# A change to a kernel

A Trainium2 kernel in raw Bass. Each change is traced through the code before it is run; then its result is given, and at the end why.

## The inputs

From the reference program:

~~~python
D_MODEL = 1024
BATCH = 1
SEQ = 256
DEPTH = 4
N_MIXERS = 3
EPS = 1e-6
SB_HEAD_DIM = 64
SB_HEADS = D_MODEL // SB_HEAD_DIM
Q_BLOCK = 128
CHUNK = 128
SG_WIDTH = D_MODEL
SG_GROUPS = 8
SG_HEAD_DIM = SG_WIDTH // SG_GROUPS
SSM_GROUP = 16
SSM_GROUPS = D_MODEL // SSM_GROUP
SSM_STATE = 64
DT_MIN = 1e-3
DT_MAX = 1e-1
D_FF = 2816
CONV_K = 3
N_A = (DEPTH + 2) // 3
N_B = (DEPTH + 1) // 3
N_C = DEPTH // 3
DEPTH_2 = 1
GRID_W = 64
CTX_LEN = 256
ROPE_THETA = 10000.0
V_HEAD_DIM = 128
QK_NOPE_DIM = 128
QK_ROPE_DIM = 64
Q_LORA_RANK = 256
KV_LORA_RANK = 256
MLA_HEADS = D_MODEL // (2 * V_HEAD_DIM)
MLA_WIDTH = MLA_HEADS * V_HEAD_DIM
QK_HEAD_DIM = QK_NOPE_DIM + QK_ROPE_DIM
HGRN_KEY_DIM = 128
HGRN_VAL_DIM = 128
HGRN_HEADS = D_MODEL // (2 * HGRN_VAL_DIM)
HGRN_WIDTH = HGRN_HEADS * HGRN_KEY_DIM
CHUNK_2 = 64
MIX_WIDTH = MLA_WIDTH + HGRN_HEADS * HGRN_VAL_DIM
IN_COLS = sum(IN_SIZES)
D_FF_2 = -(-8 * D_MODEL // (3 * 256)) * 256
_drawn_inputs = setup_inputs
def setup_inputs(seed=0):
    out = dict(first_inputs(seed))
    for name, value in second_inputs(seed + 1).items():
        if name != "x":
            out[name + "_2"] = value
    return out
def setup_inputs(seed=0):
    import zlib
    import numpy as np
    out = dict(_drawn_inputs(seed))
    spreads = {}
    factors = {'sg_norm_g': 2.915,
     'ssm_lam_re': 8.0,
     'ssm_log_dt': 2.725,
     'ssm_b_re': 3.581,
     'ssm_b_im': 3.573,
     'ssm_c_re': 3.613,
     'ssm_c_im': 3.474,
     'ffn_conv_b': 4.426,
     'ctx_2': 4.007,
     'g_norm_mix_2': 3.686,
     'g_norm_ffn_2': 3.736,
     'g_q_norm_2': 8.0,
     'w_uq_2': 2.977,
     'g_kv_norm_2': 8.0,
     'lb_fwd_2': 7.446,
     'lb_bwd_2': 8.0,
     'g_hgrn_norm_2': 8.0}
    for name, (base, spread) in spreads.items():
        noise = np.random.default_rng([zlib.crc32(name.encode()), seed]).standard_normal(out[name].shape)
        drawn = base * np.exp(spread * noise) if base else spread * noise
        out[name] = __import__('jax').numpy.asarray(drawn.astype(out[name].dtype))
    for name, factor in factors.items():
        out[name] = (out[name] * factor).astype(out[name].dtype)
    return out
~~~

## The kernel

This version passes the check below. Parts that the changes do not touch are left out, as marked.

~~~python
from contextlib import ExitStack
import numpy as np
import concourse.bass as bass
from concourse import mybir
F32 = mybir.dt.float32
R32 = mybir.dt.float32r
BF16 = mybir.dt.bfloat16
ALU = mybir.AluOpType
ACT = mybir.ActivationFunctionType
AX = mybir.AxisListType
P = 128
T = 256
D = 1024
KT = D // P
EPS = 1e-6
UNIT = 2048
RING = 3
FF = 2816
FT = FF // P
HEADS = 16
PLAN = [("qkv", 12), ("wo", 4), ("ffn", 33), ("sg", 8), ("wo", 4), ("ffn", 33), ("ssm", 4),
        ("mod", 8), ("glu", 8), ("ffn", 33), ("qkv", 12), ("wo", 4), ("ffn", 33),
        ("in2", 14), ("wo", 4), ("ffn", 33)]
STARTS = [sum(n for _, n in PLAN[:i]) for i in range(len(PLAN) + 1)]
# ... lines 25 to 31 stand in the diff
    for m, n in MODS:
        if s >= m:
            s += n
# ... lines 35 to 40 stand in the diff
    first, second, whole = slice(0, CH // 2), slice(CH // 2, CH), slice(0, CH)
    return ((first, whole), (second, second)) if d == 0 else ((first, first), (second, whole))
def vector_columns():
    at, n = {}, 0
    for name, k in (("norm_g", 4 * 2 * KT), ("final_norm_g", KT), ("sg_norm_g", KT), ("ssm_d", KT),
                    ("conv", 4 * 2 * FT * 4), ("b_mod", 6 * KT), ("g_mix", KT), ("g_ffn", KT),
                    ("g_q", 2), ("g_kv", 2), ("lb_fwd", 8), ("lb_bwd", 8), ("g_on", 1),
                    ("g_final", KT), ("c", 2 * KT), ("eps", 1),
# ... lines 49 to 54 left out
CI, CNU, CNO, CON, CMK, CTR, CRT, CTB, CRO = 0, 128, 256, 384, 512, 640, 768, 832, 896
NCST = 960
QHEADS = 4
NOPE, ROPE = 128, 64
# ... lines 59 to 62 left out
class Tally:
    def __init__(self):
# ... lines 65 to 67 left out
        self.norm = 0
        self.op = 0
        self.up = 0
# ... lines 71 to 73 left out
        self.xn = 0
        self.normed = 0
        self.wide = 0
        self.free = 0
def program(nc, wst, mst, crow, vec, cst, xin, sgw, sgb, sbc, ctxin, ropes, out):
    with ExitStack() as ctx:
# ... lines 80 to 83 left out
        raw = sb("raw", [P, RING, UNIT])
        whi = sb("whi", [P, RING, UNIT], R32)
        wlo = sb("wlo", [P, RING, UNIT], R32)
        XH = sb("XH", [P, KT, 2 * T], R32)
        XL = sb("XL", [P, KT, 2 * T], R32)
        HH = sb("HH", [P, 2, T], R32)
        HL = sb("HL", [P, 2, T], R32)
        XT = sb("XT", [P, KT, T])
        AR = sb("AR", [P, 20480])
        VEC = sb("VEC", [P, NVEC])
        CST = sb("CST", [P, NCST])
# ... lines 95 to 97 left out
        MODV = sb("MODV", [P, 6 * KT, 2])
        MODG = sb("MODG", [P, 2, KT, 2])
        SM = sb("SM", [P, 512])
        PS = ctx.enter_context(nc.psum_tensor("PS", [P, 8, 512], F32))
        def ar(off, *shape):
            n = int(np.prod(shape))
            v = AR[:, off:off + n]
# ... lines 105 to 109 left out
        ident, negU, negones, ones = (CST[:, o:o + P] for o in (CI, CNU, CNO, CON))
        tril = CST[:, CTR:CTR + P]
        rt = CST[:, CRT:CRT + 64]
        def vcol(name, i):
            return VEC[:, VC[name] + i:VC[name] + i + 1]
# ... lines 115 to 120 stand in the diff
        SQ = ar(2048, KT, T)
        CA = ar(4096, 2, 2, T)
        SG = ar(5120, 2, T)
        HID = ar(5632, 2, T)
        RMS = SM[:, 0:T]
        RSTD = SM[:, T:2 * T]
        RSTX = AR[:, 1280:1536]
        B0 = 6144
        XN = ar(B0, KT, T)
        RMSC, RCOL = SM[:, 248:250], SM[:, 250:252]
        QK = ar(B0, 2 * KT, T)
        V = ar(B0 + 4096, 2, D)
# ... lines 133 to 137 left out
        GV = ar(B0, 2, D)
# ... lines 139 to 142 left out
        GJ = ar(B0 + 8192, 2, D)
# ... lines 144 to 181 left out
        CT = ar(8192, KT, T)
# ... lines 183 to 189 left out
        RT = [AR[0:64, MW + 2560:MW + 3584], AR[0:64, 4096:5120]]
        CB = [ar(o, 4, T) for o in (16384, 2048)]
        CA1 = [ar(o, 4, T) for o in (17408, 8192)]
        W1, W2, W3 = AR[:, 3072:4096], AR[:, 4096:5120], AR[:, 18432:19456]
        M64 = VEC[:, VC["conv"]:VC["conv"] + 512]
# ... lines 195 to 204 left out
        names = ["const_in", "vec_in", "x_in", "sg_in", "s5_in", "w_hi", "w_lo", "w_used", "pp_taken",
                 "sq_ready", "norm_sum", "rms_ready", "rstd_ready", "xn_ready", "op_hi", "op_lo", "conv0",
                 "conv1", "silu_ready", "hid_ready", "hh_ready", "hl_ready", "x_in2", "gain_in", "square", "square_sum", "col_sum", "rmsc_ready",
                 "rcol_ready", "diag_ready", "row_sum", "rstd_row", "conv2", "gu_ready", "y_out", "acc_taken", "acc_ready", "setup",
                 "zc_ready", "ex_ready", "ln_ready", "sp_ready", "wb_ready", "sc_ready", "c_ready", "o_ready",
                 "gss_ready", "grms_ready", "grstd_ready", "gvn_ready", "mix_ready", "gs_ready", "gtril",
                 "gy_ready", "glu_sig", "glu_mul", "link", "s5_step", "s5_dt", "s5_den", "s5_bt", "s5_set", "s5_c2", "s5_k0",
# ... lines 212 to 218 stand in the diff
                 "d1_ready", "e1_ready", "e2_ready", "qk_ready", "kwt", "kwt_out", "s0_sum", "s_ready",
                 "at_sum", "kd_sum", "at_out", "kd_out", "su_sum", "h_out", "h_sq", "h_sum", "h_rms", "h_y"]
        S = {n: sem(n) for n in names}
# ... lines 222 to 224 left out
        def _(sp):
# ... lines 226 to 245 left out
            def loads(u0, u1):
                n = (u1 - u0) // RING if not any(u0 <= u + RING < u1 for u in RAW_USED) else 0
                if n > 1:
                    with sp.Fori(0, n) as it:
# ... lines 250 to 254 left out
            def late(n):
                if n < 2:
                    if n == 0:
                        sp.wait_ge(S["col_sum"], 1)
                elif n == 8:
                    sp.wait_ge(S["acc_taken"], 12)
                    sp.wait_ge(S["col_sum"], 7)
                elif n > 9 or n < 8:
                    sp.wait_ge(S["ml_used"], n - 1)
# ... lines 264 to 269 stand in the diff
                + [ATT1 + 7, ATT1 + 15, IN0 + RING, UNITS + 1]
            for a, b in zip(cuts, cuts[1:]):
                if a in (ATT0 + 7, ATT1 + 7):
# ... lines 273 to 281 left out
        def _(act):
            t = Tally()
            def split_hi(s, it=None):
                u, r = unit_of(s), s % RING
                step = 0 if it is None else it
                act.wait_ge(w_loaded[u % RING], 16 * (u // RING + 1) + 16 * step)
                if s >= RING:
                    act.wait_ge(S["w_used"], unit_of(s - RING) + 1 + RING * step)
                act.activation(whi[:, r, :], raw[:, u % RING, :], ACT.Copy).then_inc(S["w_hi"], 1)
            def ahead(u):
                while t.s < limit(u) and t.s <= split_index(u) + 2:
                    split_hi(t.s)
# ... lines 294 to 296 left out
            def squares(ready, src=XT):
                for mp in range(4):
                    ready(mp)
                    act.activation(SQ[:, 2 * mp:2 * mp + 2, :], src[:, 2 * mp:2 * mp + 2, :], ACT.Square)\
                        .then_inc(S["sq_ready"], 1)
            def rms():
                act.wait_ge(S["norm_sum"], t.norm + 1)
# ... lines 304 to 309 stand in the diff
                    act.wait_ge(S["xn_ready"], t.xn + 1)
                    t.xn += 1
                    if shift is None:
                        act.activation(XH[:, k, at:at + T], XN[:, k, :], ACT.Copy).then_inc(S["op_hi"], 1)
                    else:
                        sh = MODV[:, shift[0] + k, shift[1]:shift[1] + 1]
                        act.activation(XH[:, k, at:at + T], XN[:, k, :], ACT.Identity, bias=sh)\
                            .then_inc(S["op_hi"], 1)
                t.op += KT
            def fresh(i, ready):
                for mp in range(4):
                    ready(mp)
                    for k in (2 * mp, 2 * mp + 1):
                        act.activation(XH[:, k, 0:T], XT[:, k, :], ACT.Identity, scale=vcol("norm_g", i * KT + k))\
                            .then_inc(S["op_hi"], 1)
# ... lines 325 to 327 left out
            def scales():
                ahead(t.u)
                act.wait_ge(S["col_sum"], t.free + 1)
# ... lines 331 to 336 stand in the diff
                    act.wait_ge(S["normed"], t.normed + 2 * mp + 2)
                squares(ready)
                t.normed += KT
            def residual(i=None):
# ... lines 341 to 347 left out
                if i is None:
                    squares(ready)
                else:
                    fresh(i, ready)
            def ffn(layer, conv=True, aside=None, tail=None, then=None):
                u0, q0, up0, hid0 = t.u, t.pp, t.up, t.hid
                def up(j, it=None):
                    k = 0 if it is None else it
                    u = u0 + 2 + 3 * (j // 2 - 1) + j % 2 if j >= 2 else u0 + j
                    if conv:
                        act.wait_ge(S["pp_taken"], q0 + j + 1 + 2 * k)
                        for i in range(2):
                            c = VC["conv"] + (layer * FT + j) * 8 + 4 * i
                            w2 = VEC[:, c + 2:c + 3] if it is None else VEC[:, bass.ds(it * 16 + c + 2, 1)]
                            cb = VEC[:, c + 3:c + 4] if it is None else VEC[:, bass.ds(it * 16 + c + 3, 1)]
                            a = act.activation(CA[:, j % 2, i, :], UA[:, j % 2, i, :], ACT.Identity, bias=cb, scale=w2)
                        a.then_inc(S["conv0"], 1)
                        act.wait_ge(S["conv2"], up0 + j + 1 + 2 * k)
                        act.activation(SG[:, j % 2, :], CA[:, j % 2, 1, :], ACT.Silu).then_inc(S["silu_ready"], 1)
                    else:
                        act.wait_ge(S["w_used"], u + 1 + 3 * k)
                        act.activation(SG[:, j % 2, :], PS[:, 4 + (q0 + j) % 2, T:2 * T], ACT.Silu)\
                            .then_inc(S["silu_ready"], 1)
                def hidden(h, it=None):
                    k = 0 if it is None else it
                    act.wait_ge(S["hid_ready"] if conv else S["pp_taken"], (up0 if conv else q0) + 2 * h + 2 + 2 * k)
                    if h > 0:
                        act.wait_ge(S["w_used"], u0 + 2 + 3 * h + 3 * k)
                    act.activation(HH[:, :, :], HID, ACT.Copy).then_inc(S["hh_ready"], 1)
                if conv:
                    scales()
                act.preload_act_table(ACT.Silu)
                for j in range(2):
# ... lines 381 to 396 stand in the diff
                    up(2 * n + j)
                hidden(n)
                split_hi(s1 + 2)
# ... lines 400 to 407 left out
                if then is None:
                    squares(ready)
                else:
                    fresh(then, ready)
                t.u += 1
                t.pp += FT
                t.up += FT
                t.hid += FT // 2
            def silu_row(n):
                act.wait_ge(S["c_in"], 16 * n)
                act.activation(CROW, CROW, ACT.Silu).then_inc(S["c_row"], 1)
            def attention(i):
# ... lines 420 to 426 left out
                act.wait_ge(S["rcol_ready"], t.free)
# ... lines 428 to 438 left out
                n0 = t.att
                for p in range(10):
                    if p < 8:
                        act.wait_ge(S["zc_ready"], n0 + p + 1)
                        act.activation(EX[:, p % 2, :], ZC[:, p % 2, :], ACT.Exp).then_inc(S["ex_ready"], 1)
                        act.wait_ge(S["ex_ready"], n0 + p + 1)
                        act.activation(LN[:, p % 2, :], EX[:, p % 2, :], ACT.Ln, bias=1.0)\
                            .then_inc(S["ln_ready"], 1)
                    if 1 <= p < 9:
                        r = (p - 1) % 3
                        act.wait_ge(S["c_ready"], n0 + p)
                        act.activation(WB[:, (p - 1) % 2, :].rearrange("p (a b) -> p a b", a=2),
                                       PS[:, 2 * r:2 * r + 2, 0:384], ACT.Exp).then_inc(S["wb_ready"], 1)
                    if p >= 2:
                        act.wait_ge(S["o_ready"], n0 + p - 1)
                        act.activation(XH[:, p - 2, T:2 * T], PS[:, 6 + p % 2, 0:T], ACT.Copy)\
                            .then_inc(S["op_hi"], 1)
# ... lines 456 to 458 left out
            def gating(i):
                scales()
                act.wait_ge(S["rcol_ready"], t.free)
# ... lines 462 to 480 left out
                for n in range(4):
                    act.wait_ge(S["gy_ready"], n + 1)
                    act.activation(XH[:, 2 * n:2 * n + 2, T:2 * T], GU[:, 2 * n:2 * n + 2, :], ACT.Copy)\
                        .then_inc(S["op_hi"], 1)
# ... lines 485 to 492 left out
            def sines():
                for i, tab in enumerate((TS, TC)):
                    act.wait_ge(S["s5_angle"], i + 1)
                    act.activation(tab, tab, ACT.Sin, scale=-6.283185).then_inc(S["s5_table"], 1)
                act.activation(SIN1, PH, ACT.Sin, scale=6.283185).then_inc(S["s5_table"], 1)
                act.activation(COS1, COS1, ACT.Sin, scale=-6.283185).then_inc(S["s5_table"], 1)
# ... lines 499 to 505 left out
            def state_space(i):
# ... lines 507 to 519 left out
                for b in range(4):
# ... lines 521 to 524 left out
                    act.activation(XH[:, 2 * b:2 * b + 2, T:2 * T], y, ACT.Copy).then_inc(S["op_hi"], 1)
# ... lines 526 to 539 left out
            def last_mixer():
# ... lines 541 to 585 left out
                def decays(d, part):
                    b, mid = CB[d], GL[d][:, 1]
                    if part == 0:
                        act.wait_ge(S["d1_ready"], d + 1)
                        act.activation(KA[d], mid, ACT.Exp, scale=-1.0).then_inc(S["e1_ready"], 1)
# ... lines 591 to 597 left out
                    if part == 2:
                        act.activation(GL[d][:, 0], GL[d][:, 0], ACT.Exp, scale=-1.0).then_inc(S["e2_ready"], 1)
# ... lines 600 to 622 left out
                scale = float(NOPE + ROPE) ** -0.5
                act.activation(QN, PS[:, 0:2, :].rearrange("p a (b c) -> p (a b) c", b=2), ACT.Copy, scale=scale)\
                    .then_inc(S["q_out"], 1)
                act.activation(QR[0:64], PS[0:64, 2:4, :].rearrange("p a (b c) -> p (a b) c", b=2), ACT.Copy,
                               scale=scale).then_inc(S["q_out"], 1)
# ... lines 628 to 670 left out
                a.then_inc(S["op_hi"], 1)
# ... lines 672 to 676 left out
                for b in range(2):
                    act.wait_ge(S["h_sum"], b + 1)
                    act.activation(W3[:, 512 * b:512 * b + 512], PS[:, 2 + b, :], ACT.Sqrt, bias=vcol("eps", 0),
                                   scale=1.0 / P).then_inc(S["h_rms"], 1)
                for b in range(2):
                    act.wait_ge(S["h_y"], 3 + b)
                    act.activation(XH[:, 4 + 2 * b:6 + 2 * b, 0:T],
                                   W1[:, 512 * b:512 * b + 512].rearrange("p (h t) -> p h t", h=2), ACT.Copy)\
                        .then_inc(S["op_hi"], 1)
                t.op += 3
                residual()
            def landed(mp):
# ... lines 689 to 691 left out
                if mp == 2:
                    split_hi(0)
# ... lines 694 to 696 left out
            act.dma_start(CROW, crow).then_inc(S["c_in"], 16)
# ... lines 698 to 700 left out
            ffn(0, then=2)
# ... lines 702 to 705 left out
            ffn(1, then=4)
            state_space(5)
            ffn(2, then=6)
            act.dma_start(CROW, crow).then_inc(S["c_in"], 16)
# ... lines 710 to 720 stand in the diff
            norm((3 * KT, 0))
            ffn(0, conv=False)
            rms()
        @block.vector
        def _(dve):
            t = Tally()
            def split_lo(s, it=None):
                u, r = unit_of(s), s % RING
                step = 0 if it is None else it
                dve.wait_ge(S["w_hi"], s + 1 + RING * step)
                dve.tensor_tensor(wlo[:, r, :], raw[:, u % RING, :], whi[:, r, :].bitcast(F32), ALU.subtract)\
                    .then_inc(S["w_lo"], 1)
            def ahead(u):
                while t.s < limit(u) and t.s <= split_index(u) + 2:
                    split_lo(t.s)
# ... lines 736 to 738 left out
            def low(dst, src, hi, n):
                dve.wait_ge(S["op_hi"], n)
                dve.tensor_tensor(dst, src, hi.bitcast(F32), ALU.subtract).then_inc(S["op_lo"], 1)
            def rstd():
                dve.wait_ge(S["rms_ready"], t.norm + 1)
                dve.reciprocal(RSTX, RMS).then_inc(S["rstd_ready"], 1)
                dve.wait_ge(S["rstd_ready"], t.norm + 1)
                t.norm += 1
            def norm(g, src=XT, shift=None, at=0):
                rstd()
                for k in range(KT + 1):
                    if k < KT:
                        dve.scalar_tensor_tensor(XN[:, k, :], src[:, k, :], g(k), RSTX,
                                                 ALU.mult, ALU.mult).then_inc(S["xn_ready"], 1)
                    if k >= 1:
                        m = k - 1
                        if shift is None:
                            low(XL[:, m, at:at + T], XN[:, m, :], XH[:, m, at:at + T], t.op + k)
                        else:
                            dve.wait_ge(S["op_hi"], t.op + k)
                            sh = MODV[:, shift[0] + m, shift[1]:shift[1] + 1]
                            dve.scalar_tensor_tensor(XL[:, m, at:at + T], XN[:, m, :], sh,
                                                     XH[:, m, at:at + T].bitcast(F32), ALU.add, ALU.subtract)\
                                .then_inc(S["op_lo"], 1)
                t.op += KT
            def fresh_low(i, k):
                dve.wait_ge(S["op_hi"], t.op + k + 1)
                dve.scalar_tensor_tensor(XL[:, k, 0:T], XT[:, k, :], vcol("norm_g", i * KT + k),
                                         XH[:, k, 0:T].bitcast(F32), ALU.mult, ALU.subtract).then_inc(S["op_lo"], 1)
            def scales():
                ahead(t.u)
                dve.wait_ge(S["rmsc_ready"], t.free + 1)
                dve.reciprocal(RCOL, RMSC).then_inc(S["rcol_ready"], 1)
                dve.wait_ge(S["rcol_ready"], t.free + 1)
# ... lines 773 to 782 stand in the diff
                                         RSTD.unsqueeze(1).broadcast_to([P, 2, T]), ALU.mult, ALU.mult)\
                    .then_inc(S["pp_taken"], 1)
                t.u += 1
                t.pp += 1
            def norm_stream(name):
                rstd()
                for k in range(KT):
                    dve.scalar_tensor_tensor(XT[:, k, :], XT[:, k, :], vcol(name, k), RSTX, ALU.mult, ALU.mult)\
# ... lines 791 to 794 left out
            def modulated(n, bank):
                dve.wait_ge(S["mod_sum"], n + 1)
                dve.tensor_tensor(MODV[:, 16 * n:16 * n + 16, :].rearrange("p (q c) r -> p q c r", c=4),
# ... lines 798 to 801 left out
            def modulated_gain(i):
                r = 1 if i else 2
                sc = MODV[:, (3 * i + 1) * KT:(3 * i + 2) * KT, 0:r]
                name = ("g_mix", "g_ffn")[i]
# ... lines 806 to 813 stand in the diff
                    w = ML[n % 2][:, j * D:(j + 1) * D]
# ... lines 815 to 825 stand in the diff
                ahead(t.u - 1)
                for mp in range(4):
                    used(t.u)
# ... lines 829 to 837 left out
            def ffn(layer, conv=True, aside=None, then=None):
                u0, q0, up0, hid0 = t.u, t.pp, t.up, t.hid
                def take(j, it=None):
                    k = 0 if it is None else it
                    u = u0 + 2 + 3 * (j // 2 - 1) + j % 2 if j >= 2 else u0 + j
                    bank = PS[:, 4 + (q0 + j) % 2, :].rearrange("p (a b) -> p a b", a=2)
                    dve.wait_ge(S["w_used"], u + 1 + 3 * k)
                    dve.tensor_tensor(UA[:, j % 2], bank, RSTD.unsqueeze(1).broadcast_to([P, 2, T]), ALU.mult)\
                        .then_inc(S["pp_taken"], 1)
                def up(j, it=None):
                    k = 0 if it is None else it
                    bank = PS[:, 4 + (q0 + j) % 2, :].rearrange("p (a b) -> p a b", a=2)
                    if conv:
                        dve.wait_ge(S["conv0"], up0 + j + 1 + 2 * k)
                        for back in (1, 2):
                            for i in range(2):
                                c = VC["conv"] + (layer * FT + j) * 8 + 4 * i + 2 - back
                                w = VEC[:, c:c + 1] if it is None else VEC[:, bass.ds(it * 16 + c, 1)]
                                y = CA[:, j % 2, i, back:T]
                                ins = dve.scalar_tensor_tensor(y, UA[:, j % 2, i, 0:T - back], w, y, ALU.mult, ALU.add)
                            if back == 1:
                                ins.then_inc(S["conv1"], 1)
                                dve.wait_ge(S["conv1"], up0 + j + 1 + 2 * k)
                            else:
                                ins.then_inc(S["conv2"], 1)
                        dve.wait_ge(S["silu_ready"], up0 + j + 1 + 2 * k)
                        dve.tensor_tensor(HID[:, j % 2, :], CA[:, j % 2, 0, :], SG[:, j % 2, :], ALU.mult)\
                            .then_inc(S["hid_ready"], 1)
                    else:
                        if j >= 2 and j % 2 == 0:
                            dve.wait_ge(S["hl_ready"], hid0 + j // 2 + k)
                        dve.wait_ge(S["silu_ready"], up0 + j + 1 + 2 * k)
                        dve.tensor_tensor(HID[:, j % 2, :], bank[:, 0, :], SG[:, j % 2, :], ALU.mult)\
                            .then_inc(S["pp_taken"], 1)
                def hidden(h, it=None):
                    k = 0 if it is None else it
                    dve.wait_ge(S["hh_ready"], hid0 + h + 1 + k)
                    dve.tensor_tensor(HL[:, :, :], HID, HH[:, :, :].bitcast(F32), ALU.subtract)\
                        .then_inc(S["hl_ready"], 1)
                if conv:
                    scales()
                for j in range(2):
                    if conv:
                        take(j)
# ... lines 882 to 899 stand in the diff
                        take(2 * n + j)
                    split_lo(s1 + j)
                    up(2 * n + j)
                hidden(n)
                split_lo(s1 + 2)
# ... lines 905 to 907 left out
                for mp in range(4):
# ... lines 909 to 912 left out
                    if conv:
                        x = XT[:, 2 * mp:2 * mp + 2, :]
                        ins = dve.tensor_tensor(x, PS[:, mp, :].rearrange("p (a b) -> p a b", a=2), x, ALU.add)
                    else:
                        for m in (2 * mp, 2 * mp + 1):
                            ins = dve.scalar_tensor_tensor(XT[:, m, :], PS[:, mp, (m % 2) * T:(m % 2 + 1) * T],
                                                           MODV[:, 5 * KT + m, 0:1], XT[:, m, :],
                                                           ALU.mult, ALU.add)
                    ins.then_inc(S["acc_taken"], 1)
                    if then is not None:
                        for k in (2 * mp, 2 * mp + 1):
                            fresh_low(then, k)
                if then is not None:
# ... lines 926 to 930 left out
                t.up += FT
                t.hid += FT // 2
            def attention(i):
                scales()
                late = 0 if i == 1 else 8
# ... lines 936 to 941 stand in the diff
                    ahead(t.u)
                    late_rows(late + 4 + n)
                    t.u += 1
                    t.pp += 1
                if late:
                    late_sums()
                n0 = t.att
                for p in range(10):
                    r = p % 3
                    if p < 8:
                        dve.wait_ge(S["sc_ready"], n0 + p + 1)
# ... lines 953 to 955 left out
                        dve.wait_ge(S["ln_ready"], n0 + p + 1)
# ... lines 957 to 959 left out
                    if p >= 2:
                        low(XL[:, p - 2, T:2 * T], PS[:, 6 + p % 2, 0:T], XH[:, p - 2, T:2 * T], t.op + p - 1)
# ... lines 962 to 964 left out
            def angles(n):
                big = 12582912.0
                if n == 0:
# ... lines 968 to 971 left out
                    link(dve.tensor_scalar(NN, NN, big, None, ALU.subtract))
                    link(dve.tensor_tensor(PH, PH, NN, ALU.subtract))
                    link(dve.tensor_scalar(COS1, PH, 0.25, None, ALU.add))
                    link(dve.tensor_scalar(NN, COS1, big, None, ALU.add))
                    link(dve.scalar_tensor_tensor(COS1, NN, big, COS1, ALU.subtract, ALU.subtract))
# ... lines 977 to 990 left out
            def gating(i):
# ... lines 992 to 1005 left out
                dve.reciprocal(SM[:, 4:6], SM[:, 2:4]).then_inc(S["grstd_ready"], 1)
# ... lines 1007 to 1036 left out
            def link(ins):
                links[0] += 1
                ins.then_inc(S["link"], 1)
                dve.wait_ge(S["link"], links[0])
            def state_space(i):
# ... lines 1042 to 1058 left out
                def products(s):
# ... lines 1060 to 1072 left out
                    dve.tensor_tensor(wk[2], wk[2], wk[3], ALU.subtract).then_inc(S["v_ready"], 1)
                    dve.wait_ge(S["v_ready"], s + 1)
                def scans(s):
# ... lines 1076 to 1097 left out
                    if c == 0:
                        dve.wait_ge(S["jump_parts"], qd + 1)
                        dve.tensor_tensor(JRE[:, c8], JA[:, c8], JB[:, c8], ALU.subtract).then_inc(S["jump"], 1)
# ... lines 1101 to 1142 left out
            def last_mixer():
# ... lines 1144 to 1146 left out
                dve.tensor_tensor(LBD[:, :, :, 1], raw_lb[:, :, :, 1], LBM, ALU.subtract).then_inc(S["lb_d"], 1)
# ... lines 1148 to 1155 left out
                for i, (c, r, g) in enumerate(((CKV, RC, "g_kv"), (CQ, RQ, "g_q"))):
# ... lines 1157 to 1159 left out
                    dve.reciprocal(r, r).then_inc(S["crinv"], 1)
# ... lines 1161 to 1185 left out
                def context_sums(d, part):
# ... lines 1187 to 1199 left out
                    if part == 1:
                        dve.tensor_tensor(RS[d], RS[d], GL[d][:, 1], ALU.subtract).then_inc(S["scan_r"], 1)
# ... lines 1202 to 1329 left out
                dve.wait_ge(S["op_hi"], t.op + 1)
                for k in range(4):
                    ins = dve.tensor_tensor(XL[:, k, 0:T], QN[:, k, :], XH[:, k, 0:T].bitcast(F32), ALU.subtract)
                ins.then_inc(S["op_lo"], 1)
# ... lines 1334 to 1346 left out
                for b in range(2):
                    dve.wait_ge(S["h_y"], 3 + b)
                    low(XL[:, 4 + 2 * b:6 + 2 * b, 0:T],
                        W1[:, 512 * b:512 * b + 512].rearrange("p (h t) -> p h t", h=2),
                        XH[:, 4 + 2 * b:6 + 2 * b, 0:T], t.op + 2 + b)
                t.op += 3
                for mp in range(4):
                    ahead(t.u)
                    used(t.u)
                    for m in (2 * mp, 2 * mp + 1):
                        b = PS[:, 4 + t.pp % 2, (m % 2) * T:(m % 2 + 1) * T]
                        ins = dve.scalar_tensor_tensor(XT[:, m, :], b, MODV[:, 2 * KT + m, 0:1], XT[:, m, :],
# ... lines 1359 to 1364 left out
            dve.tensor_copy(IDB[:, :], ident).then_inc(S["setup"], 1)
            dve.tensor_copy(MKB[:, :], CST[:, CMK:CMK + P]).then_inc(S["setup"], 1)
            dve.wait_ge(S["gain_in"], 16)
            for k in range(KT):
                if k == 4:
                    split_lo(0)
# ... lines 1371 to 1378 left out
            dve.reciprocal(DEN, DEN).then_inc(S["s5_den"], 1)
            attention(1)
            ffn(0, then=2)
            gating(3)
            ffn(1, then=4)
# ... lines 1384 to 1393 stand in the diff
            norm(mod_gain(1, 0), XT, (3 * KT, 0))
            ffn(0, conv=False)
            norm_stream("g_final")
        @block.tensor
        def _(pe):
# ... lines 1399 to 1406 left out
            def x(k, a=0, b=T):
                return XH[:, k, a:b], XL[:, k, a:b]
# ... lines 1409 to 1416 left out
            def modulation_turned(n, bank):
                pe.wait_ge(S["mod_rows"], n + 1)
                rows = ident.rearrange("p (q r) -> p q r", r=32)[:, :, 0:2]
# ... lines 1420 to 1428 left out
            def operand(first, k, per=1):
                if first and k % per == 0:
                    pe.wait_ge(S["op_lo"], t.op + k // per + 1)
# ... lines 1432 to 1456 left out
            def scale_sums(unit, m, k):
                if (unit, m, k) == (0, 1, 3):
                    pe.wait_ge(S["square_sum"], t.free + 1)
                    for c in range(2):
                        for i in range(2):
                            mm = pe.matmul(PS[:, 6, c:c + 1], SQ[:, i, c * P:(c + 1) * P], ones[:, 0:1],
                                           start=(i == 0), stop=(i == 1))
                    mm.then_inc(S["col_sum"], 1)
                if (unit, m, k) == (1, 0, 3):
                    pe.wait_ge(S["diag_ready"], t.free + 1)
                    for c in range(2):
                        mm = pe.matmul(PS[:, 6, T + c * P:T + (c + 1) * P], ones, DG[:, c * P:(c + 1) * P],
# ... lines 1469 to 1474 stand in the diff
                    mm = pe.matmul(PS[:, 6, 0:T], ones, SQ[:, k, :], start=(k == 0), stop=(k == KT - 1))
                if mp == 3:
                    mm.then_inc(S["norm_sum"], 1)
                    t.norm += 1
# ... lines 1479 to 1482 left out
            def ffn(aside=None, free=True, then=True):
                u0, q0, hid0 = t.u, t.pp, t.hid
                def up(j, it=None):
                    k = 0 if it is None else it
                    u = u0 + 2 + 3 * (j // 2 - 1) + j % 2 if j >= 2 else u0 + j
                    if q0 + j >= 2:
                        pe.wait_ge(S["pp_taken"], q0 + j - 1 + 2 * k)
                    pe.wait_ge(S["w_lo"], split_index(u) + 1 + 3 * k)
                    slot = split_index(u) % RING
                    for m in range(2):
                        for kt in range(KT):
                            operand(it is None and j == 0 and m == 0, kt)
                            mm = product(PS[:, 4 + (q0 + j) % 2, m * T:(m + 1) * T],
                                         w(slot, kt * 256 + m * P, kt * 256 + m * P + P),
                                         x(kt), kt == 0, kt == KT - 1)
                            if free and it is None:
                                scale_sums(j, m, kt)
                    mm.then_inc(S["w_used"], 1)
# ... lines 1501 to 1538 left out
            def attention():
# ... lines 1540 to 1545 left out
                n0 = t.att
                kw = dict(skip_group_check=True)
                for p in range(10):
                    if p < 8:
                        r = p % 3
                        if p >= 3:
                            pe.wait_ge(S["wb_ready"], n0 + p - 2)
# ... lines 1553 to 1563 left out
                    if 1 <= p < 9:
                        r = (p - 1) % 3
                        pe.wait_ge(S["sp_ready"], n0 + p)
# ... lines 1567 to 1573 left out
                    if p >= 2:
                        h = p - 2
                        pe.wait_ge(S["wb_ready"], n0 + h + 1)
                        if h >= 2:
                            pe.wait_ge(S["op_lo"], t.op + h - 1)
# ... lines 1579 to 1605 left out
            def last_mixer():
# ... lines 1607 to 1613 left out
                def unit(kind, first=False):
# ... lines 1615 to 1800 left out
                pe.wait_ge(S["op_lo"], t.op + 1)
                for part in range(2):
                    for n in range(2):
# ... lines 1804 to 1807 left out
                        for k in range(4 * part, 4 * part + 4):
                            if part and n == 0 and k % 2 == 0:
                                pe.wait_ge(S["op_lo"], t.op + k // 2)
# ... lines 1811 to 1844 left out
            def state_space():
# ... lines 1846 to 1869 left out
                def outputs(s):
# ... lines 1871 to 1886 left out
                    for kk in range(2):
                        for i, (cm, cn, x5) in enumerate(((CRE, C2RE, 0), (CRE, C2RE, 2), (CIM, C2IM, 1), (CIM, C2IM, 3))):
# ... lines 1889 to 1912 left out
            ffn()
            gating()
            ffn()
# ... lines 1916 to 1926 stand in the diff
            ffn(free=False, then=False)
        @block.gpsimd
        def _(pool):
            links = [0]
            def link(ins):
                links[0] += 1
                ins.then_inc(S["s5_step"], 1)
                pool.wait_ge(S["s5_step"], links[0])
            def discretize():
# ... lines 1936 to 1957 left out
                link(pool.memset(AR[:, B0 + 8192:B0 + 10240], 0.0))
# ... lines 1959 to 2040 left out
            for s in range(8):
                (c, qd), wk = step5(s), W5[s % 2]
                tc, ts = (AR[:, B0 + o + 512 * qd:B0 + o + 512 * qd + 512] for o in (12288, 10240))
# ... lines 2044 to 2048 left out
def unit_pairs(w, pairs=None):
    k, n = w.shape
    return w.reshape(k // P, P, n // 256, 256).transpose(2, 1, 0, 3).reshape(n // 256, P, -1)
def unit_ffn(w_a, w_g, w_down):
    both = np.stack([w_a.reshape(D, FT, P), w_g.reshape(D, FT, P)], axis=2).reshape(D, FT * 2 * P)
    up, down = unit_pairs(both), w_down.reshape(FT // 2, 2, P, D).transpose(0, 2, 1, 3).reshape(FT // 2, P, -1)
    order = [up[0:2]]
    for h in range(1, FT // 2):
        order += [up[2 * h:2 * h + 2], down[h - 1:h]]
    return np.concatenate(order + [down[-1:]])
def fm(v):
    return v.reshape(-1, P).T
def kernel(**inputs):
    import numpy as _np
# ... lines 2063 to 2065 left out
    a = {k: _np.asarray(v) for k, v in inputs.items()}
    ffn = [unit_ffn(a["ffn_w_up"][i][:, :FF], a["ffn_w_up"][i][:, FF:], a["ffn_w_down"][i]) for i in range(4)]
    glu = _np.stack([a["ssm_w_glu"][0][:, :D].reshape(D, KT, P), a["ssm_w_glu"][0][:, D:].reshape(D, KT, P)],
                    axis=2).reshape(D, 2 * D)
    sg = a["sg_w_in"][0]
# ... lines 2071 to 2076 stand in the diff
              unit_pairs(a["sb_w_qkv"][1]), unit_pairs(a["sb_w_o"][1]), ffn[3]]
    win, wuq, wukv = a["w_in_2"][0], a["w_uq_2"][0], a["w_ukv_2"][0]
    col = lambda i, n: unit_pairs(win[:, i:i + n])
    rows = lambda w: w.reshape(-1, P, w.shape[1]).transpose(1, 0, 2).reshape(P, -1)
    uq = wuq.reshape(256, 4, 192)
    uq = _np.concatenate([uq[:, :, :NOPE].reshape(256, -1), uq[:, :, NOPE:].reshape(256, -1)], axis=1)
    ukv = wukv.reshape(256, 4, 2, P).transpose(0, 2, 1, 3).reshape(256, D)
    stream += [col(256, 256), col(0, 256), col(2112, 512), col(2624, 512),
               _np.concatenate([rows(win[:, 512:576]), rows(uq)], axis=1)[None], rows(ukv)[None],
               col(576, 512), col(1600, 512), col(1088, 512),
               unit_pairs(a["w_out_2"][0]), unit_ffn(a["w_up_2"][0], a["w_gate_2"][0], a["w_down_2"][0])]
    stream.append(_np.zeros((1, P, UNIT), _np.float32))
    stream = _np.concatenate(stream)
    cw, cb = a["ffn_conv_w"], a["ffn_conv_b"]
    taps = _np.concatenate([cw, cb[:, None]], axis=1).reshape(4, 4, 2, FT, P)
    taps = taps.transpose(4, 0, 3, 2, 1).reshape(P, -1)
    lb = lambda v: v.reshape(2, 4, P).transpose(2, 1, 0).reshape(P, 8)
    pairs = lambda v: v.reshape(32, P).T
    vec = _np.concatenate([
        fm(a["norm_g"].reshape(-1)), fm(a["final_norm_g"]), fm(a["sg_norm_g"][0]), fm(a["ssm_d"][0]), taps,
# ... lines 2097 to 2099 left out
        _np.stack([fm(a["c_2"][0]), fm(a["c_ctx_2"])], axis=2).reshape(P, 2 * KT),
        _np.full((P, 1), EPS, _np.float32),
        pairs(a["ssm_lam_re"][0].reshape(-1)), pairs(a["ssm_lam_im"][0].reshape(-1)),
        pairs(_np.repeat(a["ssm_log_dt"][0], 64))], axis=1)
    assert vec.shape[1] == NVEC
    i = _np.arange(P)
    swap = _np.zeros((P, 64))
    for m in range(64):
        swap[m + 16 if m % 32 < 16 else m - 16, m] = -1.0 if m % 32 < 16 else 1.0
    inv = (1.0 / 10000.0 ** (_np.arange(0, 32, 2, dtype=_np.float32) / 32)).astype(_np.float32)
    row, colm = _np.arange(T) // 64, _np.arange(T) % 64
# ... lines 2111 to 2139 left out
~~~

## The check

Each version is built for the chip and then run in the instruction-level simulator with its race detector on. The run must end, and the outputs must be finite and agree with the reference within bounds. A version can fail by a data race, a semaphore race, a deadlock, NaN or inf, wrong values, a read of memory that it has not written, or a refusal by the build. The simulator fills memory that was never written with NaN and refuses most reads of bytes that still belong to an earlier tile. The race detector takes semaphore waits and drains, with what follows from them, as order. Queue order serves between TensorE's matmuls and transposes, except in the row-tile case below; on another engine it does not order a compute instruction's write after an earlier compute instruction's read, whatever the distance. It also counts as data races, when nothing orders them, two engines on one PSUM bank and 32-partition quadrant, reads included; two matmuls from different row tiles of one tiling mode into one bank and quadrant; and two Pool instructions in which different Q7 cores both read or both write the same 16 partitions, the cores being counted from each operand's start partition. A wait on an engine's compute instruction covers its earlier compute instructions. Most reads of SBUF or PSUM bytes last written under another tensor's name are refused, padding included.

## Change 1, to the kernel above

~~~diff
--- before.py
+++ after.py
@@ -25,7 +25,7 @@
 UNITS = STARTS[-1]
 MODS = (STARTS[7], 8),
 ATT0, ATT1 = STARTS[0], STARTS[10]
-LATE = tuple(range(8, 16)) + tuple(range(8))
+LATE = tuple(range(8, 16)) + (16,) + tuple(range(8))
 def split_index(u):
     return u - sum(min(max(u - m, 0), n) for m, n in MODS)
 def unit_of(s):
@@ -35,6 +35,8 @@
     return s
 def is_mod(u):
     return any(m <= u < m + n for m, n in MODS)
+def parts(n, cut):
+    return [(i, min(i + 2, n)) for i in range(0, n, 2)] if cut else [(0, n)]
 def step5(s):
     return s % 2, s // 2
 def quarters(d):
@@ -115,6 +117,7 @@
         SCP = SM[:, 256:512].rearrange("p (k s) -> p k s", s=32)
         MROW = AR[:, 2048:2560]
         CROW = AR[:, 0:D]
+        CSS, CRMS, CINV = (AR[:, 1840 + 2 * i:1842 + 2 * i] for i in range(3))
         ML = AR[:, 2048:4096], AR[:, 4096:6144]
         UA = ar(0, 2, 2, T)
         DG = AR[:, 1024:1280]
@@ -212,7 +215,7 @@
                  "s5_angle", "s5_table", "s5_xb", "s5_turned", "s5_b", "bu_ready", "bu_mult",
                  "v_ready", "scan_ready", "rot_ready", "x5_ready", "jump", "jump_parts", "y5_ready", "y5_sum",
                  "gelu5", "silu_c", "scp_nil", "mod_rows", "mod_sum", "mod_vec", "ctx_in", "mod_gain",
-                 "c_in", "c_row", "ml_in0", "ml_in1", "ml_used",
+                 "c_in", "c_row", "ctx_rms", "ctx_inv", "ctx_diag", "ctx_row", "ml_in0", "ml_in1", "ml_used",
                  "normed", "wide_taken", "csq", "csum", "crms", "crinv", "cnormed", "kv_part", "q_out", "rot",
                  "roped", "mla_s", "mla_mx", "mla_p", "mla_pn", "mla_t", "mla_pt", "mla_o", "mla_om", "lb_d",
                  "lb_e", "hg_ready", "sig_ready", "f_ready", "lf_ready", "scan_r", "exp_r", "kw_ready",
@@ -264,6 +267,9 @@
                 sp.dma_start(ML[n % 2], mst[LATE[n]]).then_inc(S[f"ml_in{n % 2}"], 16)
             def loads_late(u0, n0):
                 for k in range(8):
+                    if k == 0 and n0:
+                        late(n0)
+                        n0 += 1
                     load(u0 + k, 0)
                     late(n0 + k)
             cuts = [RING, ATT0 + 7, ATT0 + 15] + sorted([m + RING for m, _ in MODS] + [m + n + RING for m, n in MODS])\
@@ -304,6 +310,14 @@
                 act.activation(RMS, PS[:, 6, 0:T], ACT.Sqrt, bias=vcol("eps", 0), scale=1.0 / D)\
                     .then_inc(S["rms_ready"], 1)
                 t.norm += 1
+            def context_high(p):
+                if p > 3:
+                    return
+                for k in (2 * p, 2 * p + 1):
+                    act.wait_ge(S["xn_ready"], t.xn + 1)
+                    t.xn += 1
+                    act.activation(XH[:, k, T:2 * T], XN[:, k, :], ACT.Identity, bias=MODV[:, k, 1:2])\
+                        .then_inc(S["op_hi"], 1)
             def norm(shift=None, at=0):
                 rms()
                 for k in range(KT):
@@ -331,6 +345,9 @@
                 act.activation(RMSC, PS[:, 6, 0:2], ACT.Sqrt, bias=vcol("eps", 0), scale=1.0 / D)\
                     .then_inc(S["rmsc_ready"], 1)
                 t.free += 1
+                if t.free == 8:
+                    act.wait_ge(S["ml_used"], 9)
+                    act.activation(CRMS, CSS, ACT.Sqrt, bias=vcol("eps", 0), scale=1.0 / D).then_inc(S["ctx_rms"], 1)
             def norm_stream():
                 rms()
                 def ready(mp):
@@ -381,16 +398,17 @@
                     ahead(u0 + j)
                     up(j)
                 hidden(0)
-                if aside:
-                    aside()
                 n = FT // 2 - 1
                 s1 = t.s
-                with act.Fori(0, n - 1) as it:
-                    for j in range(2):
-                        split_hi(s1 + j, it)
-                        up(2 + j, it)
-                    split_hi(s1 + 2, it)
-                    hidden(1, it)
+                for p, (b, e) in enumerate(parts(n - 1, aside)):
+                    if aside:
+                        aside(p)
+                    with act.Fori(0, e - b) as it:
+                        for j in range(2):
+                            split_hi(s1 + 3 * b + j, it)
+                            up(2 + 2 * b + j, it)
+                        split_hi(s1 + 3 * b + 2, it)
+                        hidden(1 + b, it)
                 s1 += 3 * (n - 1)
                 for j in range(2):
                     split_hi(s1 + j)
@@ -710,11 +728,8 @@
             attention(7)
             act.dma_start(CT, ctxin).then_inc(S["ctx_in"], 16)
             act.dma_start(RP[0:64], ropes).then_inc(S["ctx_in"], 16)
-            def context():
-                act.wait_ge(S["ctx_in"], 32)
-                squares(lambda mp: None, CT)
-                norm((0, 1), T)
-            ffn(3, aside=context)
+            ffn(3, aside=context_high)
+            t.op += KT
             norm_stream()
             norm((0, 0))
             last_mixer()
@@ -773,10 +788,18 @@
                 for c in range(2):
                     ins = dve.tensor_scalar(DG[:, c * P:(c + 1) * P], ident, RCOL[:, c:c + 1], None, ALU.mult)
                 ins.then_inc(S["diag_ready"], 1)
+                if t.free == 7:
+                    dve.wait_ge(S["ctx_rms"], 1)
+                    dve.reciprocal(CINV, CRMS).then_inc(S["ctx_inv"], 1)
                 dve.wait_ge(S["row_sum"], t.free + 1)
                 dve.tensor_copy(RSTD, PS[:, 6, T:2 * T]).then_inc(S["rstd_row"], 1)
                 dve.wait_ge(S["rstd_row"], t.free + 1)
                 t.free += 1
+                if t.free == 8:
+                    dve.wait_ge(S["ctx_inv"], 1)
+                    for c in range(2):
+                        ins = dve.tensor_scalar(DG[:, c * P:(c + 1) * P], ident, CINV[:, c:c + 1], None, ALU.mult)
+                    ins.then_inc(S["ctx_diag"], 1)
             def scaled(dst, scale=1.0):
                 used(t.u)
                 dve.scalar_tensor_tensor(dst, PS[:, 4 + t.pp % 2, :].rearrange("p (a b) -> p a b", a=2), scale,
@@ -806,8 +829,8 @@
                 g = VEC[:, VC[name]:VC[name] + KT].unsqueeze(2).broadcast_to([P, KT, r])
                 dve.scalar_tensor_tensor(MODG[:, i, :, 0:r], sc, 1.0, g, ALU.add, ALU.mult).then_inc(S["mod_gain"], 1)
             def late_rows(n):
-                if n % 8 == 0:
-                    dve.wait_ge(S["c_row"], n // 8 + 1)
+                if n in (0, 9):
+                    dve.wait_ge(S["c_row"], n // 9 + 1)
                 dve.wait_ge(S[f"ml_in{n % 2}"], 16 * (n // 2 + 1))
                 for j in range(2):
                     q = 16 + 2 * LATE[n] + j
@@ -815,11 +838,29 @@
                     ins = dve.tensor_tensor_reduce(w, w, CROW, 1.0, 0.0, ALU.mult, ALU.add, MODV[:, q, 0:1])
                 ins.then_inc(S["ml_used"], 1)
             def late_sums():
-                dve.wait_ge(S["ml_used"], 16)
+                dve.wait_ge(S["ml_used"], 17)
                 v = MODV[:, 16:48, 0]
                 dve.tensor_tensor(v, v, VEC[:, VC["b_mod"] + 16:VC["b_mod"] + 48], ALU.add).then_inc(S["mod_vec"], 1)
                 dve.wait_ge(S["mod_vec"], 2)
                 modulated_gain(1)
+            def context_squares(n):
+                dve.wait_ge(S[f"ml_in{n % 2}"], 16 * (n // 2 + 1))
+                for c in range(2):
+                    w = ML[n % 2][:, c * D:(c + 1) * D]
+                    ins = dve.tensor_tensor_reduce(w, w, w, 1.0, 0.0, ALU.mult, ALU.add, CSS[:, c:c + 1])
+                ins.then_inc(S["ml_used"], 1)
+            def context_operand(p):
+                if p == 0:
+                    dve.wait_ge(S["ctx_in"], 32)
+                    dve.wait_ge(S["ctx_row"], 1)
+                    link(dve.tensor_copy(RSTX, PS[:, 6, 0:T]))
+                for k in (2 * p, 2 * p + 1) if p < 4 else ():
+                    dve.scalar_tensor_tensor(XN[:, k, :], CT[:, k, :], MODG[:, 0, k, 1:2], RSTX, ALU.mult, ALU.mult)\
+                        .then_inc(S["xn_ready"], 1)
+                for k in (2 * p - 2, 2 * p - 1) if p else ():
+                    dve.wait_ge(S["op_hi"], t.op + k + 1)
+                    dve.scalar_tensor_tensor(XL[:, k, T:2 * T], XN[:, k, :], MODV[:, k, 1:2],
+                                             XH[:, k, T:2 * T].bitcast(F32), ALU.add, ALU.subtract).then_inc(S["op_lo"], 1)
             def mod_gain(i, s):
                 return lambda k: MODG[:, i, k, s:s + 1]
             def residual(i):
@@ -882,18 +923,19 @@
                     ahead(u0 + j)
                     up(j)
                 hidden(0)
-                if aside:
-                    aside()
                 n = FT // 2 - 1
                 s1 = t.s
-                with dve.Fori(0, n - 1) as it:
-                    for j in range(2):
-                        if conv:
-                            take(2 + j, it)
-                        split_lo(s1 + j, it)
-                        up(2 + j, it)
-                    split_lo(s1 + 2, it)
-                    hidden(1, it)
+                for p, (b, e) in enumerate(parts(n - 1, aside)):
+                    if aside:
+                        aside(p)
+                    with dve.Fori(0, e - b) as it:
+                        for j in range(2):
+                            if conv:
+                                take(2 + 2 * b + j, it)
+                            split_lo(s1 + 3 * b + j, it)
+                            up(2 + 2 * b + j, it)
+                        split_lo(s1 + 3 * b + 2, it)
+                        hidden(1 + b, it)
                 s1 += 3 * (n - 1)
                 for j in range(2):
                     if conv:
@@ -936,6 +978,9 @@
                 for n in range(8):
                     ahead(t.u)
                     scaled(QK[:, 2 * n:2 * n + 2, :], 0.125 if n < 4 else 1.0)
+                    if n == 3 and late:
+                        context_squares(late)
+                        late += 1
                     if n >= 4:
                         late_rows(late + n - 4)
                 for n in range(4):
@@ -1384,10 +1429,8 @@
             state_space(5)
             ffn(2, then=6)
             attention(7)
-            def context():
-                dve.wait_ge(S["ctx_in"], 32)
-                norm(mod_gain(0, 1), CT, (0, 1), T)
-            ffn(3, aside=context)
+            ffn(3, aside=context_operand)
+            t.op += KT
             norm_stream("final_norm_g")
             norm(mod_gain(0, 0), XT, (0, 0))
             last_mixer()
@@ -1469,6 +1512,11 @@
                                        start=True, stop=True)
                     mm.then_inc(S["row_sum"], 1)
                     t.free += 1
+                if (unit, m, k, t.free) == (1, 1, 5, 8):
+                    pe.wait_ge(S["ctx_diag"], 1)
+                    for c in range(2):
+                        mm = pe.matmul(PS[:, 6, c * P:(c + 1) * P], ones, DG[:, c * P:(c + 1) * P], start=True, stop=True)
+                    mm.then_inc(S["ctx_row"], 1)
             def sums(mp):
                 pe.wait_ge(S["sq_ready"], 4 * t.norm + mp + 1)
                 for k in (2 * mp, 2 * mp + 1):
@@ -1916,11 +1964,8 @@
             state_space()
             ffn()
             attention()
-            def context():
-                for mp in range(4):
-                    sums(mp)
-                t.op += KT
-            ffn(context, then=False)
+            t.op += KT
+            ffn(then=False)
             for mp in range(4):
                 sums(mp)
             last_mixer()
@@ -2071,6 +2116,7 @@
     wm = a["w_mod_2"][0]
     mod, wm = unit_pairs(wm[:, :2 * D]), wm[:, 2 * D:]
     late = wm.T.reshape(16, 2, P, D).transpose(0, 2, 1, 3).reshape(16, P, UNIT)
+    late = _np.concatenate([late, a["ctx_2"][0].reshape(2, P, D).transpose(1, 0, 2).reshape(1, P, UNIT)])
     stream = [unit_pairs(a["sb_w_qkv"][0]), unit_pairs(a["sb_w_o"][0]), ffn[0],
               unit_pairs(sg[:, D:]), unit_pairs(sg[:, :D]), unit_pairs(a["sg_w_o"][0]), ffn[1],
               unit_pairs(a["ssm_w_in"][0]), mod, unit_pairs(glu), ffn[2],
~~~

### Trace

1. Hunks, in order.
- `LATE` gains index 16 at position 8, and `parts` is added.
- `CSS`, `CRMS`, `CINV` are `AR` 1840:1846.
- Four semaphores are added: `ctx_rms`, `ctx_inv`, `ctx_diag`, `ctx_row`.
- `loads_late` issues one more `late` at k = 0 in the second pass.
- ScalarE: `context_high(p)`, an extra Sqrt in `scales`, `ffn` loop cut into parts, old `context` removed, `t.op += KT` after `ffn(3)`.
- VectorE: `CINV`, a second `DG` write, new `late_rows` thresholds, `late_sums` at 17, `context_squares`, `context_operand`, loop in parts, `t.op += KT` after `ffn(3)`.
- TensorE: a broadcast into `PS[:, 6, 0:T]` at (1, 1, 5, 8). The old `context` goes, and `t.op += KT` now stands before `ffn(then=False)`.
- Host: `late` becomes 17 blocks, the last being token-major context.

2. Late-row counts. The first pass uses n = 0..7. The second runs `context_squares(8)` at unit 3, then `late = 9`, then `late_rows(9..12)` for units 4..7 and `late_rows(13..16)` for units 8..11. That makes 17 `ml_used` increments, which matches `late_sums`. Row 8 waits `ml_in0` at 16*(4+1) = 80, and n = 0, 2, 4, 6, 8 are five loads into slot 0. Row 9 waits `ml_in1` at 80, after 1, 3, 5, 7, 9. `c_row` is asked for 1 at n = 0 and 9//9+1 = 2 at n = 9. `LATE[9]` is 0, so q = 16. The counts agree.

3. Does the SP queue block? Its order is late(8), load 7, late(9), load 8, late(10) at `ml_used` 9, load 9, late(11) at 10, on to load 14, late(16) at 15. Late(12) needs row 10, consumed at unit 5, where `ahead` wants units up to 7, already loaded. Late(16) needs row 14, consumed at unit 9, where `ahead` wants unit 11, loaded before late(13). Late(8) waits `col_sum` 7, which comes in unit 0 of attention(7), long before load 7 is needed. No cycle here.

4. Context statistics. Host block 16 puts token c*128+p in partition p, columns c*D..., and `context_squares` reduces each half into `CSS[:, c]`. ScalarE takes the root with scale 1/D and eps after waiting `ml_used` 9. VectorE waits `ctx_rms`, takes the reciprocal, and waits `ctx_inv` before reading `CINV`. Whether anything in attention uses `AR` 1840:1846 meanwhile lies in left-out lines. So does the declared shape of `mst`.

5. `DG` rewritten: could TensorE still be reading the first one? VectorE has passed `wait_ge(S["row_sum"], t.free + 1)`, and that increment rides the last matmul reading `DG`. Bank 6: the `RSTD` copy is waited through `rstd_row`, and `ctx_diag` follows it, so TensorE writes columns 0:256 with no other engine in the bank. The ScalarE read of `PS[:, 6, 0:2]` precedes `rmsc_ready`, hence `diag_ready`. Both reads are finished. The later `sums` overwrite follows `sq_ready`, which follows `acc_taken`, issued after the linked `RSTX` copy. This access is ordered.

6. Loop parts. n = 10, so `parts(9, ...)` gives (0,2), (2,4), (4,6), (6,8), (8,9). At part 0 trip 0 j = 2, at part 2 b = 4 gives j = 10, and at part 4 b = 8 gives j = 18. Split indices move by 3b, a multiple of `RING`, and bank parity is unchanged by 2b. `context_high` makes k = 0..7 over p = 0..3. `context_operand` writes `XL` for k = 0..7 over p = 1..4. `XN` is 6144:8192 and `CT` 8192:10240, disjoint. Eight `op_hi` and eight `op_lo` increments are made.

7. Removed blocks. The old contexts raised `sq_ready` by 4 and used one `norm_sum`, `rms_ready` and `rstd_ready`. ScalarE, VectorE and TensorE all drop that `t.norm` step together, so these counts still match.

8. Now the `t.op` accounting on TensorE. Question: is the increment in the right place? `operand` does `pe.wait_ge(S["op_lo"], t.op + k // per + 1)`, reading `t.op` when called. In `ffn`, `up(0)` calls `operand(it is None and j == 0 and m == 0, kt)` with per = 1. Let P be the number of `op_lo` increments before the eight that `fresh_low` makes for an FFN. The ordinary sequences, such as `ffn()` after `gating()`, enter with nothing added, and their first operand must wait for P+1..P+8. A base above P would ask for increments that come only after `up(0)`. A base below P would read `XL` before it is ordered. So the ordinary base acts as P, whatever relative addition the left-out part of `ffn` makes. Attention's own waits, `t.op + h - 1`, use the same convention of a count taken before the group.

9. In the new text, `attention()` is followed by `t.op += KT` and then `ffn(then=False)`. Thus `up(0)`, m = 0, kt = 0 waits for `op_lo` ≥ P+9, and kt = 7 for P+16. The old code added KT inside `context`, passed to `ffn` as `aside`; VectorE's and ScalarE's asides came after `hidden(0)`, and their t.op still holds the right base.

10. Who can make increment P+9? After `fresh_low` of attention(7) has brought P+8, the next VectorE `op_lo` is in `context_operand(1)`, past part 0's loop. Before that VectorE must pass `scales()`: `dve.wait_ge(S["rmsc_ready"], t.free + 1)` with value 8. ScalarE gives this only after `act.wait_ge(S["col_sum"], t.free + 1)`, value 8. TensorE gives `col_sum` 8 in `scale_sums(0, 1, 3)`, that is in m = 1 of `up(0)`, after all operand waits of m = 0. TensorE waits for VectorE, VectorE for ScalarE, ScalarE for TensorE.

11. Could another path satisfy it? Pool has no `op_lo` increment in its printed lines. ScalarE only raises `op_hi`. VectorE's earlier increments are all spent in P+8, since attention(7) produces the same kinds of groups as attention(1), which enters its FFN without the added 8. The cycle holds on every schedule, because each engine runs its own stream in order.

12. Weighing. The arithmetic, late loads, bank 6 reuse and part loops hold on the printed lines. The early `t.op += KT` on TensorE makes the first operand wait of the fourth FFN name an increment that its own completion must precede. Unseen uses of `AR` 1840:1846 are only possible faults. The forecast is that the run stops in the fourth FFN with TensorE on `op_lo`, ScalarE on `col_sum` and VectorE on `rmsc_ready`.

Verdict before the run: it deadlocks (chance of passing: 6 in 100).

### Result

The version deadlocked.

~~~text
DeadlockException: Deadlock detected!
simulate(): machine quiescent with 51 timeline(s) still parked — deadlock:
  core 0 I-12181: parked on SemWait { wait: SyncWait { sync_type: semaphore, id: 96, ant_name: Some("barrier_Pool_Activation_PE_DVE_SP_gather"), wait_mode: sem_ge_imm, wait_value: Some(4), wait_reg: None }, receive_overhead_ns: 8 }
  core 0 I-12197: parked on SemWait { wait: SyncWait { sync_type: semaphore, id: 106, ant_name: Some("w_lo"), wait_mode: sem_ge_reg, wait_value: None, wait_reg: Some("SP_tmp_271") }, receive_overhead_ns: 0 }
  core 0 I-1408: parked on SemWait { wait: SyncWait { sync_type: semaphore, id: 126, ant_name: Some("col_sum"), wait_mode: sem_ge_imm, wait_value: Some(8), wait_reg: None }, receive_overhead_ns: 8 }
  core 0 I-3592: parked on SemWait { wait: SyncWait { sync_type: semaphore, id: 127, ant_name: Some("rmsc_ready"), wait_mode: sem_ge_imm, wait_value: Some(8), wait_reg: None }, receive_overhead_ns: 7 }
[cut]
~~~

## Trying a fix

Steps 9 and 10 found it: `col_sum` 8 is ScalarE's wait and `rmsc_ready` 8 VectorE's; TensorE's `op_lo` line falls in the cut. The early `t.op += KT` is the fault. It must follow `ffn(then=False)`, as on the other two engines, so `last_mixer()` keeps its base.

~~~diff
--- before.py
+++ after.py
@@ -1965,6 +1965,6 @@
             ffn()
             attention()
+            ffn(then=False)
             t.op += KT
-            ffn(then=False)
             for mp in range(4):
                 sums(mp)
~~~

The fourth FFN's first operands again wait for P+1 to P+8, which attention(7) supplies, so `col_sum` 8 can be raised. The added KT still reaches `last_mixer()`, whose base counts the eight context increments. The remaining risk is a fault hidden so far: another use of `AR` 1840:1846 in left-out lines, or a race around `RSTX`, `DG` or bank 6. The printed waits order the latter three, so a pass is likely. Chance of passing: 87 in 100.

The patched version passed the check.

The run confirms that the fourth FFN no longer deadlocks and that `last_mixer()` gets a base that the check accepts; the patched version was not run on a chip. The patch cures the fault and gives up nothing of the change: the parted loops and the context statistics stay. The addition could as well stand after the `sums` loop, which does not read `t.op`. No run tested the other hunks alone.

## Why change 1 failed

The deciding rule is in the code: `operand` reads `t.op` when it is called, so a group may be added to the base only once the waits for the group before it have been issued. Before the change the addition sat in TensorE's `context`, handed to `ffn` as an aside; it likely ran after `up(0)`, but the lines that call it are left out.

A chip would hang as well (not run): the hang page of the Trainium skill names an unsatisfiable set of semaphore waits as a cause.

The trace in hindsight. Steps 8 to 10 decided it, and they hold. Recounted: 17 `ml_used` increments, the `ml_in0` and `ml_in1` thresholds of 80, five loop parts, eight `op_hi` and eight `op_lo`. Step 8 took the ordinary base by inference, since the addition inside TensorE's `ffn` is left out; the passing order bears it out. Step 4 left open the use of `AR` 1840:1846 during attention and the shape of `mst`. The patched version keeps both unchanged, so the check finds no fault in either.

To carry over. When the bump of a counter from which waits are computed moves within one engine's stream, as here when a helper is removed, recompute the waits that now read the new value. Check that the increment each one names does not depend on anything which that wait holds back.
